# Rescheduling of attention events over the weight-piece slots, with reordered start-up loads and hi/lo splits

A Trainium2 kernel in raw Bass, reviewed for correctness before it was run.

## The reference

~~~python
import math
import jax, jax.numpy as jnp
from jax import lax
import numpy as np
D_MODEL = 1024
BATCH = 1
SEQ = 512
DEPTH = 2
H_A = 8
HD_A = 64
DILATED_PAIRS = ((128, 1), (512, 4), (2048, 16))
H_B = 8
HD_B = 64
H_C = 8
Q_LORA = 256
KV_LORA = 128
NOPE_C = 64
ROPE_C = 32
V_C = 64
ROPE_THETA = 10000.0
N_BRANCHES = 3
BRANCH_WIDTH = 512
N_BUCKETS = 32
MAX_DISTANCE = 2048
Q_BLOCK = 128
N_GROUPS = 4
EXPERTS_PER_GROUP = 4
N_EXPERTS = 16
TOP_K = 2
D_FF_EXPERT = 256
EPS = 1e-6
IN_SPLIT_SIZES = (3 * H_A * HD_A, 3 * H_B * HD_B, H_B, Q_LORA, KV_LORA, ROPE_C, N_BRANCHES * D_MODEL)
D_IN = 3 * H_A * HD_A + 3 * H_B * HD_B + H_B + Q_LORA + KV_LORA + ROPE_C + N_BRANCHES * D_MODEL
kernel_name = 'hybrid_dilated_fox_mla_hiermoe'
def rms_norm(x, g):
    xf = x.astype(jnp.float32)
    y = xf * lax.rsqrt(jnp.mean(xf * xf, axis=-1, keepdims=True) + EPS)
    return (y * g.astype(jnp.float32)).astype(x.dtype)
def t5_bucket(dist):
    max_exact = N_BUCKETS // 2
    log_ratio = np.log(np.maximum(dist, max_exact) / max_exact) / np.log(MAX_DISTANCE / max_exact)
    large = np.minimum(max_exact + (log_ratio * (N_BUCKETS - max_exact)).astype(np.int32), N_BUCKETS - 1)
    return np.where(dist < max_exact, dist, large).astype(np.int32)
def rope_tables(positions, dim):
    half = dim // 2
    inv_freq = ROPE_THETA ** (-jnp.arange(half, dtype=jnp.float32) / half)
    ang = positions.astype(jnp.float32)[..., None] * inv_freq
    return jnp.cos(ang)[:, :, None, :], jnp.sin(ang)[:, :, None, :]
def apply_rope(x, cos, sin):
    half = x.shape[-1] // 2
    x1, x2 = x[..., :half], x[..., half:]
    c, s = cos.astype(x.dtype), sin.astype(x.dtype)
    return jnp.concatenate([x1 * c - x2 * s, x1 * s + x2 * c], axis=-1)
def dilated_branch(q, k, v, rel_bias, window_sub, dil):
    b, s_len, h, hd = q.shape
    n_sub = s_len // dil
    nb = -(-n_sub // Q_BLOCK)
    pad_end = nb * Q_BLOCK - n_sub
    def to_sub(t):
        return t.reshape(b, n_sub, dil, h, hd).transpose(0, 2, 3, 1, 4)
    qs = jnp.pad(to_sub(q), ((0, 0), (0, 0), (0, 0), (0, pad_end), (0, 0))).reshape(b, dil, h, nb, Q_BLOCK, hd)
    def kv_blocks(t):
        t = jnp.pad(to_sub(t), ((0, 0), (0, 0), (0, 0), (Q_BLOCK, pad_end), (0, 0)))
        t = t.reshape(b, dil, h, nb + 1, Q_BLOCK, hd)
        return jnp.concatenate([t[:, :, :, :-1], t[:, :, :, 1:]], axis=4)
    kb, vb = kv_blocks(k), kv_blocks(v)
    qi = np.arange(Q_BLOCK)[:, None]
    km = np.arange(2 * Q_BLOCK)[None, :]
    dist = qi + Q_BLOCK - km
    band = (dist >= 0) & (dist <= window_sub)
    valid = band[None] & ((np.arange(nb)[:, None, None] > 0) | (km[None] >= Q_BLOCK))
    bias = rel_bias[t5_bucket(np.maximum(dist, 0) * dil)].astype(jnp.float32).transpose(2, 0, 1)
    scores = jnp.einsum('bchnqd,bchnkd->bchnqk', qs, kb, preferred_element_type=jnp.float32) / math.sqrt(hd)
    scores = jnp.where(valid, scores + bias[:, None], -jnp.inf)
    m = jnp.max(scores, axis=-1, keepdims=True)
    p = jnp.exp(scores - m)
    den = jnp.sum(p, axis=-1, keepdims=True)
    o = jnp.einsum('bchnqk,bchnkd->bchnqd', p.astype(v.dtype), vb, preferred_element_type=jnp.float32) / den
    lse = (m + jnp.log(den))[..., 0]
    o = o.reshape(b, dil, h, nb * Q_BLOCK, hd)[:, :, :, :n_sub].transpose(0, 3, 1, 2, 4).reshape(b, s_len, h, hd)
    lse = lse.reshape(b, dil, h, nb * Q_BLOCK)[:, :, :, :n_sub].transpose(0, 3, 1, 2).reshape(b, s_len, h)
    return o, lse
def dilated_mixture(q, k, v, rel_bias):
    outs, lses = [], []
    for window, dil in DILATED_PAIRS:
        o, lse = dilated_branch(q, k, v, rel_bias, window // dil, dil)
        outs.append(o)
        lses.append(lse)
    w = jax.nn.softmax(jnp.stack(lses, axis=0), axis=0)
    o = jnp.sum(jnp.stack(outs, axis=0) * w[..., None], axis=0)
    return o.astype(q.dtype)
def causal_block_attention(q, k, v, scale, log_decay_cum=None):
    b, h, s_len, _ = q.shape
    dv = v.shape[-1]
    nb = s_len // Q_BLOCK
    kpos = jnp.arange(s_len)
    def one_block(j):
        start = j * Q_BLOCK
        qb = lax.dynamic_slice_in_dim(q, start, Q_BLOCK, axis=2)
        s = jnp.einsum('bhqd,bhkd->bhqk', qb, k, preferred_element_type=jnp.float32) * scale
        if log_decay_cum is not None:
            cq = lax.dynamic_slice_in_dim(log_decay_cum, start, Q_BLOCK, axis=2)
            s = s + cq[..., :, None] - log_decay_cum[..., None, :]
        qpos = start + jnp.arange(Q_BLOCK)
        s = jnp.where(kpos[None, :] <= qpos[:, None], s, -jnp.inf)
        p = jax.nn.softmax(s, axis=-1)
        return jnp.einsum('bhqk,bhkd->bhqd', p.astype(v.dtype), v)
    out = lax.map(one_block, jnp.arange(nb))
    return jnp.moveaxis(out, 0, 2).reshape(b, h, s_len, dv)
def hierarchical_moe(xn, w_rg, b_rg, w_re, b_re, w_g, w_u, w_d):
    b, s_len, d = xn.shape
    t = xn.reshape(-1, d)
    g_logits = jnp.einsum('td,dg->tg', t, w_rg, preferred_element_type=jnp.float32) + b_rg.astype(jnp.float32)
    p_group = jax.nn.softmax(g_logits, axis=-1)
    pg_top, g_idx = lax.top_k(p_group, 1)
    e_logits = (jnp.einsum('td,de->te', t, w_re, preferred_element_type=jnp.float32)
                + b_re.astype(jnp.float32)).reshape(-1, N_GROUPS, EXPERTS_PER_GROUP)
    e_sel = jnp.einsum('tge,tg->te', e_logits, jax.nn.one_hot(g_idx[:, 0], N_GROUPS, dtype=jnp.float32))
    ev, e_idx = lax.top_k(e_sel, TOP_K)
    w_e = jax.nn.softmax(ev, axis=-1) * pg_top
    gid = g_idx * EXPERTS_PER_GROUP + e_idx
    gates = jnp.sum(jax.nn.one_hot(gid, N_EXPERTS, dtype=jnp.float32) * w_e[..., None], axis=1).astype(t.dtype)
    y = jnp.zeros_like(t)
    for e in range(N_EXPERTS):
        hid = jax.nn.silu(t @ w_g[e]) * (t @ w_u[e])
        y = y + gates[:, e:e + 1] * (hid @ w_d[e])
    return y.reshape(b, s_len, d)
def setup_inputs(seed: int = 0) -> dict:
    key = jax.random.key(seed)
    ks = jax.random.split(key, 26)
    f32 = jnp.float32
    L = DEPTH
    def dense(k, shape, fan_in):
        return jax.random.normal(k, shape, f32) * fan_in ** -0.5
    def gain(k, shape):
        return 1.0 + 0.05 * jax.random.normal(k, shape, f32)
    x = jax.random.normal(ks[0], (BATCH, SEQ, D_MODEL), f32)
    offset = jax.random.randint(ks[1], (BATCH, 1), 0, 4096, dtype=jnp.int32)
    positions = offset + jnp.arange(SEQ, dtype=jnp.int32)[None, :]
    return {
        'x': x,
        'positions': positions,
        'rel_bias': 0.1 * jax.random.normal(ks[2], (N_BUCKETS, H_A), f32),
        'norm_mix': gain(ks[3], (L, D_MODEL)),
        'w_in': dense(ks[4], (L, D_MODEL, D_IN), D_MODEL),
        'b_forget': 1.0 + 2.0 * jax.random.uniform(ks[5], (L, H_B), f32),
        'gq_a': gain(ks[6], (L, HD_A)),
        'gk_a': gain(ks[7], (L, HD_A)),
        'gq_b': gain(ks[8], (L, HD_B)),
        'gk_b': gain(ks[9], (L, HD_B)),
        'gq_c': gain(ks[10], (L, NOPE_C + ROPE_C)),
        'gk_c': gain(ks[11], (L, NOPE_C + ROPE_C)),
        'norm_cq': gain(ks[12], (L, Q_LORA)),
        'norm_ckv': gain(ks[13], (L, KV_LORA)),
        'w_uq': dense(ks[14], (L, Q_LORA, H_C * (NOPE_C + ROPE_C)), Q_LORA),
        'w_ukv': dense(ks[15], (L, KV_LORA, H_C * (NOPE_C + V_C)), KV_LORA),
        'w_branch': dense(ks[16], (L, N_BRANCHES, BRANCH_WIDTH, D_MODEL), BRANCH_WIDTH),
        'w_out': dense(ks[17], (L, D_MODEL, D_MODEL), D_MODEL),
        'norm_ffn': gain(ks[18], (L, D_MODEL)),
        'w_router_group': dense(ks[19], (L, D_MODEL, N_GROUPS), D_MODEL),
        'b_router_group': 0.01 * jax.random.normal(ks[20], (L, N_GROUPS), f32),
        'w_router_expert': dense(ks[21], (L, D_MODEL, N_EXPERTS), D_MODEL),
        'b_router_expert': 0.01 * jax.random.normal(ks[22], (L, N_EXPERTS), f32),
        'w_expert_gate': dense(ks[23], (L, N_EXPERTS, D_MODEL, D_FF_EXPERT), D_MODEL),
        'w_expert_up': dense(ks[24], (L, N_EXPERTS, D_MODEL, D_FF_EXPERT), D_MODEL),
        'w_expert_down': dense(ks[25], (L, N_EXPERTS, D_FF_EXPERT, D_MODEL), D_FF_EXPERT),
    }
def reference(x, positions, rel_bias, norm_mix, w_in, b_forget, gq_a, gk_a, gq_b, gk_b, gq_c, gk_c,
              norm_cq, norm_ckv, w_uq, w_ukv, w_branch, w_out, norm_ffn, w_router_group, b_router_group,
              w_router_expert, b_router_expert, w_expert_gate, w_expert_up, w_expert_down):
    b, s_len, d = x.shape
    cos, sin = rope_tables(positions, ROPE_C)
    split_points = [int(i) for i in np.cumsum(IN_SPLIT_SIZES)[:-1]]
    for l in range(DEPTH):
        xn = rms_norm(x, norm_mix[l])
        h = xn @ w_in[l]
        ha, hb, hf, hcq, hckv, hkr, hg = jnp.split(h, split_points, axis=-1)
        qa, ka, va = [t.reshape(b, s_len, H_A, HD_A) for t in jnp.split(ha, 3, axis=-1)]
        o_a = dilated_mixture(rms_norm(qa, gq_a[l]), rms_norm(ka, gk_a[l]), va, rel_bias)
        o_a = o_a.reshape(b, s_len, BRANCH_WIDTH)
        qb, kb, vb = [t.reshape(b, s_len, H_B, HD_B).transpose(0, 2, 1, 3) for t in jnp.split(hb, 3, axis=-1)]
        log_f = jax.nn.log_sigmoid(hf.astype(jnp.float32) + b_forget[l].astype(jnp.float32))
        cum = jnp.cumsum(log_f, axis=1).transpose(0, 2, 1)
        o_b = causal_block_attention(rms_norm(qb, gq_b[l]), rms_norm(kb, gk_b[l]), vb, 1.0 / math.sqrt(HD_B), cum)
        o_b = o_b.transpose(0, 2, 1, 3).reshape(b, s_len, BRANCH_WIDTH)
        qc = (rms_norm(hcq, norm_cq[l]) @ w_uq[l]).reshape(b, s_len, H_C, NOPE_C + ROPE_C)
        kvc = (rms_norm(hckv, norm_ckv[l]) @ w_ukv[l]).reshape(b, s_len, H_C, NOPE_C + V_C)
        q_nope = rms_norm(qc[..., :NOPE_C], gq_c[l][:NOPE_C])
        q_rope = apply_rope(rms_norm(qc[..., NOPE_C:], gq_c[l][NOPE_C:]), cos, sin)
        k_nope = rms_norm(kvc[..., :NOPE_C], gk_c[l][:NOPE_C])
        vc = kvc[..., NOPE_C:]
        k_rope = apply_rope(rms_norm(hkr, gk_c[l][NOPE_C:])[:, :, None, :], cos, sin)
        q_full = jnp.concatenate([q_nope, q_rope], axis=-1).transpose(0, 2, 1, 3)
        k_full = jnp.concatenate([k_nope, jnp.broadcast_to(k_rope, (b, s_len, H_C, ROPE_C))], axis=-1).transpose(0, 2, 1, 3)
        o_c = causal_block_attention(q_full, k_full, vc.transpose(0, 2, 1, 3), 1.0 / math.sqrt(NOPE_C + ROPE_C))
        o_c = o_c.transpose(0, 2, 1, 3).reshape(b, s_len, BRANCH_WIDTH)
        branches = jnp.stack([o_a, o_b, o_c], axis=2)
        proj = jnp.einsum('bsgc,gcd->bsgd', branches, w_branch[l])
        gates = jax.nn.sigmoid(hg.reshape(b, s_len, N_BRANCHES, d))
        x = x + jnp.sum(gates * proj, axis=2) @ w_out[l]
        x = x + hierarchical_moe(rms_norm(x, norm_ffn[l]), w_router_group[l], b_router_group[l],
                                 w_router_expert[l], b_router_expert[l], w_expert_gate[l],
                                 w_expert_up[l], w_expert_down[l])
    return x
_drawn_inputs = setup_inputs
def setup_inputs(seed=0):
    import zlib
    import numpy as np
    out = dict(_drawn_inputs(seed))
    spreads = {}
    factors = {'gq_a': 3.174, 'gk_c': 4.558, 'b_router_group': 2.984, 'b_router_expert': 3.836}
    for name, (base, spread) in spreads.items():
        noise = np.random.default_rng([zlib.crc32(name.encode()), seed]).standard_normal(out[name].shape)
        drawn = base * np.exp(spread * noise) if base else spread * noise
        out[name] = __import__('jax').numpy.asarray(drawn.astype(out[name].dtype))
    for name, factor in factors.items():
        out[name] = (out[name] * factor).astype(out[name].dtype)
    return out
~~~

## The kernel before

This version passed the check below.

Parts that the change does not touch are left out, as marked.

~~~python
from contextlib import ExitStack
import math
import numpy as np
import concourse.bass as bass
from concourse import mybir
F32 = mybir.dt.float32
F32R = mybir.dt.float32r
BF16 = mybir.dt.bfloat16
I32 = mybir.dt.int32
ALU = mybir.AluOpType
ACT = mybir.ActivationFunctionType
AX_X = mybir.AxisListType.X
P = 128
D = 1024
SEQ = 512
DEPTH = 2
KD = D // P
NT = SEQ // P
H = 8
HD = 64
BW = H * HD
NOPE, ROPE = 64, 32
QH = NOPE + ROPE
HALF = ROPE // 2
Q_LORA, KV_LORA = 256, 128
N_BUCKETS, MAX_DISTANCE = 32, 2048
DILATED_PAIRS = ((128, 1), (512, 4), (2048, 16))
NG, EG, NE, FF = 4, 4, 16, 256
EPS = 1e-6
MASKED = -1.0e30
COL_SMALL = 6 * BW
N_SMALL = H + Q_LORA + KV_LORA + ROPE
COL_GATE = COL_SMALL + N_SMALL
LEAD = 2
NCH = 23
RAW, HL = 4, 3
BIAS_LEN = SEQ + P
def shape_constants():
# ... lines 39 to 52 left out
    tri = (j >= p).astype(np.float32)
    mask = np.where(j <= p + SEQ - P, 0.0, MASKED).astype(np.float32)
    sel = np.zeros((3 * 32, H, P), np.float32)
    for h in range(H):
        sel[[h, 32 + h, 64 + h], h] = -scale
    freq = np.broadcast_to(np.float32(10000.0) ** (-np.arange(HALF, dtype=np.float32) / HALF), (P, HALF))
    first = np.broadcast_to(np.arange(4, 0, -1, dtype=np.float32), (P, 4))
    return {"ident": np.eye(P, dtype=np.float32), "hot": hot, "tri": tri, "mask": mask,
            "sel": sel.reshape(96, H * P), "freq": np.ascontiguousarray(freq, np.float32),
            "first": np.ascontiguousarray(first),
            "erow": np.ascontiguousarray(np.broadcast_to(np.arange(NE, dtype=np.float32), (P, NE))),
            "tok_id": np.tile(np.arange(SEQ, dtype=np.float32).reshape(NT, P).T, (1, 2)),
            "iota": np.ascontiguousarray(np.broadcast_to(np.arange(P, dtype=np.float32), (P, P)))}
GROUPS = [("qk", 0, KD, BW), ("qk", 1, KD, BW), ("v", 0, KD, BW), ("small", 0, KD, N_SMALL),
          ("qk", 2, KD, BW), ("qk", 3, KD, BW), ("v", 1, KD, BW),
          ("uq", 0, 2, 4 * QH), ("uq", 1, 2, 4 * QH), ("gate", 0, KD, 512), ("branch", 0, 4, 512),
          ("ukv", 0, 1, 512), ("ukv", 1, 1, 512), ("gate", 1, KD, 512), ("branch", 1, 4, 512)]
for _b in (1, 2):
    for _c in (0, 1):
        GROUPS += [("gate", 2 * _b + _c, KD, 512), ("branch", 2 * _b + _c, 4, 512)]
GROUPS += [("out", 0, KD, 512), ("out", 1, KD, 512)]
PIECES = [(g, k) for g, grp in enumerate(GROUPS) for k in range(grp[2])]
NP_ = len(PIECES)
START = {g: min(s for s, pc in enumerate(PIECES) if pc[0] == g) for g in range(len(GROUPS))}
END = {g: START[g] + GROUPS[g][2] - 1 for g in START}
GID = {(n, i): g for g, (n, i, _, _) in enumerate(GROUPS)}
OUT0 = START[GID["out", 0]]
MERGED_TURN = {OUT0 - 2: range(0, KD // 2), OUT0 + 2: range(KD // 2, KD)}
PAIRS = [(b, qt, c) for b in range(3) for qt in range(NT) for c in range(H // 2)]
PAIR_SLOT = []
_s = END[GID["v", 0]] + 1
for _b, _qt, _c in PAIRS:
    PAIR_SLOT.append(_s)
    _s += 1 if _b > 0 and _qt == 0 else 2
PAIR_SLOT.append(_s)
EVENTS = {}
for _p, (_b, _qt, _c) in enumerate(PAIRS):
    _s, _next = PAIR_SLOT[_p], PAIR_SLOT[_p + 1]
    EVENTS.setdefault((_s, 1), []).append(("scores", _p))
    EVENTS.setdefault((_next, 0) if _next == _s + 1 else (_s + 1, 2), []).append(("turn", 2 * _p))
    EVENTS.setdefault((_next, 0) if _next == _s + 1 else (_s + 1, 3), []).append(("turn", 2 * _p + 1))
    EVENTS.setdefault((_next, 2), []).append(("weigh", _p))
POSTS = [("qk", 0), ("qk", 1), ("qk", 2), ("qk", 3), ("uq", 0), ("uq", 1), ("ukv", 0), ("ukv", 1)]
POST_AT = {GID[p]: j for j, p in enumerate(POSTS)}
POST_PE = {}
POST_LAG = {"qk": 7, "uq": 9, "ukv": 7}
for _j, _p in enumerate(POSTS):
    _e = END[GID[_p]] + POST_LAG[_p[0]] + (3 if _p == ("uq", 1) else 1 if _p == ("ukv", 1) else 0)
    POST_PE.setdefault(_e, []).append((_j, (0, 1)))
    POST_PE.setdefault(_e + 1, []).append((_j, (2, 3)))
def posts_done(j, n):
    return j + 1 if j < 4 else 4 + NT * (j - 4) + n + 1
SMALL_END = END[GID["small", 0]]
C_TR = {SMALL_END + 9: [("cum",)], SMALL_END + 12: [("C", 0)], SMALL_END + 13: [("C", 1)],
        SMALL_END + 14: [("C", 2)]}
O_SLOT = {}
for _p, (_b, _qt, _c) in enumerate(PAIRS):
    if _c == H // 2 - 1:
        O_SLOT.setdefault(PAIR_SLOT[_p + 1], []).append((_b, _qt))
def turn_order():
    order = {}
    for s in range(OUT0):
        for key in turns_of(s):
            order[key] = len(order)
    return order
def turns_of(s):
    keys = list(C_TR.get(s, []))
    for j, toks in POST_PE.get(s, []):
        keys += [("Q", j, t) for t in toks]
    return keys
TURN = turn_order()
SOFT = {0: 1.0 / math.sqrt(HD), 1: 1.0 / math.sqrt(HD), 2: 1.0 / math.sqrt(QH)}
def build(nc, t):
    ctx = ExitStack()
    with ctx:
        def sb(name, shape, dt=F32):
            return ctx.enter_context(nc.sbuf_tensor(name, shape, dt))
        def sem(name):
            return ctx.enter_context(nc.semaphore(name))
        bank = [ctx.enter_context(nc.psum_tensor(f"bank{i}", [P, 512], F32)) for i in range(8)]
        acc, sc_bank, turn, o_bank = bank[0:4], bank[4:6], bank[6], bank[7]
        with nc.sbuf_tensor("x_rows", [P, NT, D], F32) as x_rows:
            pass
# ... lines 136 to 162 left out
        cT = [oT1[:, :, 0, :], oT1[:, :, 1, :], cT_kv[:, :, 0, :]]
        ident = sb("ident", [P, P])
        tri = gate_t[:, 0, :]
        mask = sb("mask", [P, SEQ])
# ... lines 167 to 233 left out
        xn_dram = nc.dram_tensor("xn_dram", [SEQ, D], F32, kind="Internal").ap()
        yslots = nc.dram_tensor("yslots", [P, NCH, D], F32, kind="Internal").ap()
        hot = head_odd[0:N_BUCKETS + 1, :, :].rearrange("p b c -> p (b c)")[:, 0:BIAS_LEN]
        biasT = squares[0:H, :, :].rearrange("p a b -> p (a b)")[:, 0:BIAS_LEN]
        bias_dram = nc.dram_tensor("bias_dram", [H, 16, BIAS_LEN], F32, kind="Internal")
        OV = ["w", "x", "idx", "hi", "lo", "used", "turned", "xhi", "xT", "th", "silu", "hid", "hturned", "hhi",
              "hT", "y0", "y1", "out"]
        NAMES = ["gcol_in", "gains_in", "bias_in", "x_again", "hi_ready", "lo_ready", "piece_used", "acc_done",
# ... lines 242 to 251 left out
        RAW_SEMS = [sem(f"raw_in{i}") for i in range(RAW)]
# ... lines 253 to 258 left out
        S = {n: sem(n) for n in NAMES}
# ... lines 260 to 269 left out
        x_in = [sem(f"x_in{n}") for n in range(NT)]
        ident_in, table_in, const_in, bias_mm, bias_sb, bias_out, rope_ready, set_ready, rope_steps = (
            sem(n) for n in ("ident_in", "table_in", "const_in", "bias_mm", "bias_sb", "bias_out",
                             "rope_ready", "set_ready", "rope_steps"))
        N_CONST = 6
        sel_in, slots_set = sem("sel_in"), sem("slots_set")
        pool_c = sem("pool_c")
        LO_TURN = {}
        for key in sorted(TURN, key=TURN.get):
            if key[0] == "C":
                LO_TURN[key] = len(LO_TURN)
        block = ctx.enter_context(nc.Block())
        N_GAINS = 8 + 4 + 2 + 3 + 2 + 1
        n_gate = sum(grp[0] == "gate" for grp in GROUPS)
        n_units = 2 * len(PAIRS)
        PER_LAYER = {
# ... lines 286 to 447 left out
        def turn_chunk_rows(src, inc):
            for b in range(2):
                for k in range(4):
                    mm = nc.tensor.transpose(xg_bank[b][:, k * P:(k + 1) * P],
                                             src[:, (4 * b + k) * P:(4 * b + k + 1) * P], ident[:])
                mm.then_inc(inc, 1)
        def turn_hidden(inc):
            for k in range(2):
                mm = nc.tensor.transpose(hid_bank[:, k * P:(k + 1) * P], hid[:, k * P:(k + 1) * P], ident[:])
            mm.then_inc(inc, 1)
        def chunk_T(x_, half, b):
# ... lines 459 to 656 left out
        def experts_dve(dve, layer):
# ... lines 658 to 697 left out
            if layer + 1 < DEPTH:
                now[0] = layer + 1
                for i in range(LEAD):
                    split_lo(i, width_of(i))
                now[0] = layer
# ... lines 703 to 838 left out
            step(ts(r1[:, 9, :], r1[:, 9, :], 0.5, None, ALU.mult))
            step(tt(r1[:, 10, :], r1[:, 9, :], r1[:, 5, :], ALU.mult))
        @block.sync
        def _(sp):
            def load_gcol(layer):
                with nc.allow_non_contiguous_dma(reason="gains as columns"):
                    sp.dma_start(gcol[:, 0:KD], t["norm_mix"].rearrange("l (k p) -> l p k", p=P)[layer])\
                        .then_inc(gcol_in, 16)
            def load_piece(i):
                if i >= RAW or now[0]:
                    sp.wait_ge(lo_ready, of(lo_ready, max(0, i - RAW + 1)))
                g, k = PIECES[i]
                w_in = t["w_in"][now[0]]
                name, idx, _, width = GROUPS[g]
                dst = raw[:, i % RAW, 0:width]
                if name in ("qk", "v", "small", "gate"):
                    col = {"qk": [0, BW, 3 * BW, 4 * BW], "v": [2 * BW, 5 * BW], "small": [COL_SMALL],
                           "gate": [COL_GATE + 512 * c for c in range(6)]}[name][idx]
                    src = w_in[k * P:(k + 1) * P, col:col + width]
                elif name == "uq":
                    src = t["w_uq"][now[0]][k * P:(k + 1) * P, idx * width:(idx + 1) * width]
                elif name == "ukv":
                    src = t["w_ukv"][now[0]][:, idx * 512:(idx + 1) * 512]
                elif name == "branch":
                    b, c = idx // 2, idx % 2
                    src = t["w_branch"].rearrange("l g c d -> l (g c) d")[now[0]][
                        b * BW + k * P:b * BW + (k + 1) * P, c * 512:(c + 1) * 512]
                else:
                    src = t["w_out"][now[0]][k * P:(k + 1) * P, idx * 512:(idx + 1) * 512]
                sp.dma_start(dst, src).then_inc(RAW_SEMS[i % RAW], 16)
            def load_bias(q):
                sp.dma_start(bias_a[16 * q:16 * (q + 1), :, :], skew(bias_dram, q)).then_inc(bias_in, 16)
            load_gcol(0)
            sp.dma_start(ident[:], t["ident"]).then_inc(ident_in, 16)
            for i in range(RAW):
                load_piece(i)
            sp.wait_ge(set_ready, 1)
            sp.dma_start(relb[0:N_BUCKETS, :], t["rel_bias"]).then_inc(table_in, 16)
            sp.dma_start(hot, t["hot"]).then_inc(table_in, 16)
            sp.dma_start(freq[:], t["freq"]).then_inc(const_in, 16)
            with nc.allow_non_contiguous_dma(reason="512 positions, once"):
                sp.dma_start(pos_i[:], t["positions"].rearrange("b (n p) -> p (b n)", p=P)).then_inc(const_in, 16)
            sp.dma_start(mask[:], t["mask"]).then_inc(const_in, 16)
            sp.dma_start(first[:], t["first"]).then_inc(const_in, 16)
            sp.dma_start(erow[:], t["erow"]).then_inc(const_in, 16)
            sp.dma_start(tok_id[:], t["tok_id"]).then_inc(const_in, 16)
            load_piece(RAW)
            load_piece(RAW + 1)
            sp.wait_ge(bias_sb, 2)
            sp.dma_start(bias_dram[:], biasT.unsqueeze(1).broadcast_to([H, 16, BIAS_LEN])).then_inc(bias_out, 16)
            for layer in range(DEPTH):
                now[0] = layer
                if layer:
                    for i in range(RAW, RAW + 2):
                        load_piece(i)
                    for n in range(NT):
                        sp.wait_ge(x_done, of(x_done, n + 1) - NT)
                        sp.dma_start(t["out"].rearrange("b (n p) d -> (b n) p d", p=P)[n], x_rows[:, n, :])\
                            .then_inc(x_moved, 16)
                for i in range(RAW + 2, NP_):
                    if 3 * RAW <= i < 3 * RAW + 8:
                        if i == 3 * RAW:
                            sp.wait_ge(bias_out, 16)
                            if layer:
                                sp.wait_ge(x_first, of(x_first, 0))
                        load_bias(i - 3 * RAW)
                    if i == END[GID["branch", 3]] + RAW:
# ... lines 906 to 940 left out
        def _(pe):
# ... lines 942 to 956 left out
            def tiles_turn(layer):
                pe.wait_ge(ident_in, 16)
                for n_t in range(NT):
                    if layer:
# ... lines 961 to 963 left out
                    for kt in range(KD):
                        mm = pe.transpose(wide_bank(0, kt)[:, n_t * P:(n_t + 1) * P],
                                          x_rows[:, n_t, kt * P:(kt + 1) * P], ident[:])
                        if n_t == NT - 1:
                            mm.then_inc(wide_done, 1)
            def wide_turn(w, kts=range(KD)):
                for kt in kts:
# ... lines 971 to 981 left out
                    for n_t in range(NT):
                        mm = pe.transpose(wide_bank(w, kt)[:, n_t * P:(n_t + 1) * P],
                                          rows[:, n_t, kt * P:(kt + 1) * P], ident[:])
                    mm.then_inc(wide_done, 1)
                    if w == 2 and kt >= 4:
                        router(kt - 4)
            def piece(s, toks):
# ... lines 989 to 1022 left out
                if toks[-1] == NT - 1 and k < nk - 1:
                    mm.then_inc(piece_used, 1)
            def scores(p):
                b, qt, c = PAIRS[p]
                w = P * (qt + 1)
# ... lines 1028 to 1047 left out
            def turn_probs(u):
                qt = PAIRS[u // 2][1]
                pe.wait_ge(scaled, of(scaled, u + 1))
                for kt in range(qt + 1):
                    mm = pe.transpose(sc_bank[u % 2][:, kt * P:(kt + 1) * P],
                                      prob[:, u % 2, kt * P:(kt + 1) * P], ident[:])
                mm.then_inc(probs_turned, 1)
            def weigh(p):
                b, qt, c = PAIRS[p]
                v = (v_a, v_b, v_c)[b]
# ... lines 1058 to 1067 left out
                mm.then_inc(pv_done, 1)
            def attend(s, pos):
                for kind, n in EVENTS.get((s, pos), []):
                    if kind == "scores":
                        scores(n)
                    elif kind == "turn":
                        turn_probs(n)
                    else:
                        weigh(n)
            def other_turn(key):
                n = TURN[key]
                if n:
                    pe.wait_ge(turn_read, of(turn_read, n))
                if key[0] == "cum":
                    pe.wait_ge(fz_dve, of(fz_dve, 6))
                    for n_t in range(NT):
                        mm = pe.matmul(turn[0:96, n_t * P:SEQ], lf96[:, n_t, :], tri[:, 0:SEQ - n_t * P],
                                       start=(n_t == 0), stop=(n_t == NT - 1))
                elif key[0] == "C":
                    c0 = H + key[1] * P
                    pe.wait_ge(c_ready, of(c_ready, 1))
                    for n_t in range(NT):
                        mm = pe.transpose(turn[:, n_t * P:(n_t + 1) * P], small[:, n_t, c0:c0 + P], ident[:])
                else:
                    _, j, n_t = key
                    pe.wait_ge(post_done, of(post_done, posts_done(j, n_t)))
                    for c in range(4):
                        if j < 4:
                            mm = pe.transpose(turn[:, c * P:(c + 1) * P],
                                              head_rows[j % 2][:, n_t, c * P:(c + 1) * P], ident[:])
                        else:
                            mm = pe.transpose(turn[0:QH, c * P:(c + 1) * P],
                                              head_rows[j % 2][:, n_t, c * QH:(c + 1) * QH], ident[:])
                mm.then_inc(turn_done, 1)
            for layer in range(DEPTH):
                now[0] = layer
                tiles_turn(layer)
                for s in range(NP_):
                    if s == 2 and layer == 0:
                        bias_table()
                    if s in MERGED_TURN:
                        wide_turn(1, MERGED_TURN[s])
                    keys = turns_of(s)
                    for n in range(NT):
                        attend(s, n)
                        for key in keys[n // 2:n // 2 + 1] if n % 2 == 0 else []:
                            other_turn(key)
                        piece(s, (n,))
                    for key in keys[2:]:
                        other_turn(key)
                wide_turn(2)
                for k in range(4, KD):
                    router(k)
                pe.wait_ge(logits_copied, of(logits_copied, 1))
                for n in range(NT):
                    mm = pe.transpose(sc_bank[1][:, n * 32:n * 32 + NG + NE], lgT[:, n * P:(n + 1) * P],
                                      ident[0:NG + NE, 0:NG + NE])
                mm.then_inc(logits_turned, 1)
                experts_pe(pe)
        @block.scalar
        def _(act):
            def square_rows(w, n, layer):
                if w == 1:
                    sums_read(act, GID["out", 1], n)
                elif layer:
                    act.wait_ge(x_done, of(x_done, n + 1) - NT)
                else:
                    act.wait_ge(x_in[n], 16)
                cols = slice(512 if w == 1 else 0, D)
                act.activation(rows[:, n, cols], x_rows[:, n, cols], ACT.Square, accum_out=ssx[:, n:n + 1])\
                    .then_inc(sum_ready, 1)
            def square_left():
                for n in range(NT):
                    sums_read(act, GID["out", 0], n)
                    act.wait_ge(wide_done, of(wide_done, 2 * KD))
                    act.activation(rows[:, n, 0:512], x_rows[:, n, 0:512], ACT.Square, accum_out=ssh[:, n:n + 1])\
                        .then_inc(sum_ready, 1)
            for n in range(NT):
                act.dma_start(x_rows[:, n, :], t["x"].rearrange("b (n p) d -> (b n) p d", p=P)[n]).then_inc(x_in[n], 16)
            def bias_rows():
                act.wait_ge(bias_mm, 2)
                half = BIAS_LEN // 2
                for c in range(2):
                    act.activation(biasT[:, c * half:(c + 1) * half], bank[6 + c][0:H, 0:half], ACT.Copy)\
                        .then_inc(bias_sb, 1)
            def rope_tables():
                act.wait_ge(rope_ready, 1)
                act.activation(sinT[:], rope_t[:, 0, 0:NT * HALF].rearrange("p (n f) -> p n f", n=NT), ACT.Sin)\
                    .then_inc(rope_steps, 1)
                act.activation(cosT[:], rope_t[:, 1, 0:NT * HALF].rearrange("p (n f) -> p n f", n=NT), ACT.Sin)\
                    .then_inc(rope_steps, 1)
            def wide_hi_of(w, kts=range(KD)):
                for kt in kts:
                    act.wait_ge(wide_done, of(wide_done, KD * w + kt + 1))
                    if w == 0 and kt == 0:
                        act.wait_ge(gcol_in, of(gcol_in, 16))
                        if now[0]:
                            act.wait_ge(y_done, of(y_done, 0))
                    if kt == 0 and w == 1 and now[0] == 0:
                        act.wait_ge(slots_set, 16)
                    if kt == 0 and w:
                        multiplied(act, END[GID["gate", 5]] if w == 1 else NP_ - 1)
                    scale = (gcol[:, kt:kt + 1], 0.5, 1.0)[w]
                    act.activation(xT[:, 0, kt, :], wide_bank(w, kt)[:], ACT.Copy, scale=scale).then_inc(wide_hi, 1)
            def expo(u):
                w = P * (PAIRS[u // 2][1] + 1)
                act.wait_ge(shifted, of(shifted, u + 1))
                act.activation(prob[:, u % 2, 0:w], prob[:, u % 2, 0:w], ACT.Exp, scale=-1.0,
                               bias=nmax[:, u % 2:u % 2 + 1],
                               accum_out=den[:, u % 2:u % 2 + 1]).then_inc(probs_ready, 1)
            def probs_turn(u):
                w = P * (PAIRS[u // 2][1] + 1)
                act.wait_ge(probs_turned, of(probs_turned, u + 1))
# ... lines 1181 to 1190 left out
            def turned(key):
                act.wait_ge(turn_done, of(turn_done, TURN[key] + 1))
                if key[0] == "cum":
                    act.activation(cum[:], turn[0:96, :], ACT.Copy).then_inc(turn_read, 1)
                elif key[0] == "C":
                    act.wait_ge(sum_ready, of(sum_ready, NT))
                    if now[0]:
                        act.wait_ge(x_moved, 16 * NT * now[0])
                    act.activation(cT[key[1]][:, 0, :], turn[:], ACT.Copy, scale=gc[:, key[1]:key[1] + 1])\
                        .then_inc(turn_hi, 1)
                else:
                    _, j, n_t = key
                    ts = slice(n_t * P, (n_t + 1) * P)
                    if j < 4:
                        dst = (qT_a, kT_a, qT_b, kT_b)[j][:, :, ts]
                        act.activation(dst, turn[:].rearrange("p (c s) -> p c s", c=4), ACT.Copy,
                                       scale=ghead[:, j:j + 1]).then_inc(turn_read, 1)
                    else:
                        if n_t == 0:
                            act.wait_ge(pv_done, of(pv_done, 4 * NT))
                        full = q_c if j < 6 else kT_c
                        dst = full[0:QH, 4 * (j % 2):4 * (j % 2) + 4, ts]
                        act.activation(dst, turn[0:QH, :].rearrange("p (c s) -> p c s", c=4), ACT.Copy,
                                       scale=ghead[0:QH, 4 + (j - 4) // 2:5 + (j - 4) // 2]).then_inc(turn_read, 1)
            def squares_of(j):
                width = (512, 4 * QH, 512)[(j - 2) // 2 if j >= 4 else 0]
                for n in range(NT):
                    m = 4 * j + n
                    act.wait_ge(rows_copied, of(rows_copied, m + 1))
                    if m == 0 and now[0] == 0:
                        act.wait_ge(bias_out, 16)
                    if m >= 2:
                        act.wait_ge(sq_summed, of(sq_summed, m - 1))
                    if m == 8:
                        act.wait_ge(cum_split, of(cum_split, 1))
                    act.activation(squares[:, m % 2, 0:width], head_rows[j % 2][:, n, 0:width], ACT.Square)\
                        .then_inc(sq_ready, 1)
                if j >= 6:
                    if j == 6:
                        act.wait_ge(pv_done, of(pv_done, 4 * NT))
                    for n in range(NT):
                        act.activation(v_c[:, n, 256 * (j - 6):256 * (j - 5)].rearrange("p (h c) -> p h c", h=4),
                                       head_rows[j % 2][:, n, :].rearrange("p (h c) -> p h c", h=4)[:, :, NOPE:],
                                       ACT.Copy).then_inc(v_copied, 1)
            for layer in range(DEPTH):
                now[0] = layer
                if layer:
                    for i in range(LEAD):
                        split_hi(i, width_of(i))
                wide_hi_of(0)
                if layer == 0:
                    for i in range(LEAD):
                        split_hi(i, width_of(i))
                for s in range(NP_):
                    if 1 <= s <= NT:
                        square_rows(0, s - 1, layer)
                    if s == 3 and layer == 0:
                        bias_rows()
                    if s == 6 and layer == 0:
                        rope_tables()
                    if s == END[GID["qk", 0]]:
                        act.wait_ge(gains_in, of(gains_in, 16 * N_GAINS))
                        act.wait_ge(scale_ready, of(scale_ready, 1))
                    if s in MERGED_TURN:
                        wide_hi_of(1, MERGED_TURN[s])
                    if s == END[GID["out", 0]] + 3:
                        square_left()
                    for _, n in EVENTS.get((s, 0), []):
                        probs_turn(n)
                    if s:
                        g = PIECES[s - 1][0]
                        if END[g] == s - 1 and GROUPS[g][0] == "gate":
                            for n in range(NT):
                                act.wait_ge(acc_done, of(acc_done, 4 * g + n + 1))
                                if GROUPS[g][1]:
                                    act.wait_ge(branch_ready, of(branch_ready, 4 * (GROUPS[g][1] - 1) + n + 1))
                                act.activation(gate_t[:, n, :], acc[n][:], ACT.Tanh, scale=rsh[:, n:n + 1])\
                                    .then_inc(gate_read, 1)
                    if s + LEAD < NP_:
                        split_hi(s + LEAD, width_of(s + LEAD))
                    for key in turns_of(s)[0:1]:
                        turned(key)
                    for pos in range(1, NT):
                        for kind, n in EVENTS.get((s, pos), []):
                            if kind == "scores":
                                expo(2 * n)
                                expo(2 * n + 1)
                            elif kind == "turn":
                                probs_turn(n)
                    for key in turns_of(s)[1:]:
                        turned(key)
                    for b, qt in O_SLOT.get(s, []):
                        heads_hi(b, qt)
                    for g, j in POST_AT.items():
                        if s == END[g] + 2:
                            squares_of(j)
                    if s == SMALL_END + 2:
                        act.wait_ge(small_copied, of(small_copied, NT))
                        act.wait_ge(sq_summed, of(sq_summed, 8))
                        for c, (c0, c1) in enumerate(((H, H + Q_LORA), (H + Q_LORA, H + Q_LORA + KV_LORA),
                                                      (H + Q_LORA + KV_LORA, N_SMALL))):
                            for n in range(NT):
                                m = NT * c + n
                                if m >= 4:
                                    act.wait_ge(csq_ready, of(csq_ready, m - 3))
                                act.activation(squares[:, (m % 4) // 2, 256 * (m % 2):256 * (m % 2) + c1 - c0], small[:, n, c0:c1], ACT.Square,
                                               accum_out=ssc[:, c, n:n + 1]).then_inc(csq_ready, 1)
                        act.wait_ge(fz_dve, of(fz_dve, 2))
                        act.activation(fz[:, 2, :], fz[:, 1, :], ACT.Exp, scale=-1.0).then_inc(fz_act, 1)
                        act.wait_ge(fz_act, of(fz_act, 1))
                        act.activation(fz[:, 3, :], fz[:, 2, :], ACT.Ln, bias=1.0).then_inc(fz_act, 1)
                act.activation(wrh[:], wr[:], ACT.Copy).then_inc(wr_split, 1)
                for n in range(NT):
                    square_rows(1, n, layer)
                wide_hi_of(2)
                act.wait_ge(router_done, of(router_done, 1))
                act.activation(lgT, sc_bank[0][0:NG + NE, :], ACT.Copy).then_inc(logits_copied, 1)
# ... lines 1308 to 1316 left out
        def _(dve):
# ... lines 1318 to 1323 left out
            def rope_angles():
# ... lines 1325 to 1330 left out
                ROUND = 1.5 * 2.0 ** 23
# ... lines 1332 to 1339 left out
                LIM = 3.1415925
# ... lines 1341 to 1343 left out
            def scaled_rows():
                dve.wait_ge(scale_ready, of(scale_ready, 2))
                dve.wait_ge(experts_const, of(experts_const, 48))
                for n in range(NT):
                    nc.vector.scalar_tensor_tensor(out=rows[:, n, :], in0=x_rows[:, n, :], scalar=rsx[:, n:n + 1],
                                                   in1=grow, op0=ALU.mult, op1=ALU.mult).then_inc(rows_ready, 1)
            def wide_lo_of(w, kts=range(KD)):
                for kt in kts:
                    dve.wait_ge(wide_hi, of(wide_hi, KD * w + kt + 1))
# ... lines 1353 to 1380 left out
            def turned_lo(key):
                dve.wait_ge(turn_hi, of(turn_hi, LO_TURN[key] + 1))
                k = key[1]
                nc.vector.scalar_tensor_tensor(out=cT[k][:, 1, :], in0=turn[:], scalar=gc[:, k:k + 1],
                                               in1=cT[k][:, 0, :].bitcast(F32), op0=ALU.mult,
                                               op1=ALU.subtract).then_inc(turn_read, 1)
# ... lines 1387 to 1428 left out
                    if n == 0 and idx == 0:
                        dve.wait_ge(x_again, of(x_again, 16 * NT))
                    nc.vector.tensor_tensor(x_rows[:, n, cs], x_rows[:, n, cs], src, ALU.add).then_inc(acc_read, 1)
            def after_read(g, n):
                name, idx, _, _ = GROUPS[g]
                if name not in ("qk", "uq", "ukv", "v", "small", "branch"):
                    return
                if name == "branch" and idx >= 2:
                    dve.wait_ge(merged, of(merged, 4 * (idx - 2) + n + 1))
                sums_read(dve, g, n)
                s_ = {"v": v_copied, "small": small_copied, "branch": branch_ready}.get(name, rows_copied)
                dve.sem_inc(s_, 1)
            def sums_of(j):
                name = POSTS[j][0]
                ssq = ssq2[:, j % 2]
                for n in range(NT):
                    m = 4 * j + n
                    dve.wait_ge(sq_ready, of(sq_ready, m + 1))
                    if n == 0 and j >= 2:
                        dve.wait_ge(post_done, of(post_done, posts_done(j - 2, NT - 1)))
                    sq = squares[:, m % 2, :]
                    if name == "qk":
                        nc.vector.tensor_reduce(ssq[:, n, :], sq.rearrange("p (h c) -> p h c", h=H), AX_X, ALU.add)\
                            .then_inc(sq_summed, 1)
                    elif name == "uq":
                        v = sq[:, 0:4 * QH].rearrange("p (h c) -> p h c", h=4)
                        nc.vector.tensor_reduce(ssq[:, n, 0:4], v[:, :, 0:NOPE], AX_X, ALU.add)
                        nc.vector.tensor_reduce(ssq[:, n, 4:8], v[:, :, NOPE:], AX_X, ALU.add).then_inc(sq_summed, 1)
                    else:
                        v = sq.rearrange("p (h c) -> p h c", h=4)
                        nc.vector.tensor_reduce(ssq[:, n, 0:4], v[:, :, 0:NOPE], AX_X, ALU.add).then_inc(sq_summed, 1)
            for layer in range(DEPTH):
                now[0] = layer
                wide_lo_of(0)
                if layer == 0:
                    for i in range(LEAD):
                        split_lo(i, width_of(i))
                for s in range(NP_):
                    if s == 4 and layer == 0:
                        rope_angles()
                    if s == OUT0:
                        for n in range(NT):
                            read_group(PIECES[s - 1][0], n)
                        dve.wait_ge(merged, of(merged, 16))
                        for n in range(NT):
                            dve.sem_inc(rows_ready, 1)
                    if s in MERGED_TURN:
                        wide_lo_of(1, MERGED_TURN[s])
                    g = PIECES[s - 1][0] if s else None
                    ended = s and s != OUT0 and END[g] == s - 1 and GROUPS[g][0] != "gate"
                    pair = [n for pos in range(NT) for kind, n in EVENTS.get((s, pos), []) if kind == "scores"]
                    if ended:
                        read_group(g, 0)
                        read_group(g, 1)
                    for p in pair:
                        shift(2 * p)
                    if ended:
                        read_group(g, 2)
                    for p in pair:
                        shift(2 * p + 1)
                    if ended:
                        read_group(g, 3)
                        for n in range(NT):
                            after_read(g, n)
                    for key in turns_of(s):
                        if key in LO_TURN:
                            turned_lo(key)
                    for b, qt in O_SLOT.get(s, []):
                        heads_lo(b, qt)
                    if s + LEAD < NP_:
                        split_lo(s + LEAD, width_of(s + LEAD))
                    for p in pair:
                        scale(p)
# ... lines 1502 to 1535 left out
                scaled_rows()
                wide_lo_of(2)
                route(dve)
                experts_dve(dve, layer)
# ... lines 1540 to 1654 left out
_INS = ["x", "positions", "rel_bias", "norm_mix", "w_in", "b_forget", "gq_a", "gk_a", "gq_b", "gk_b", "gq_c", "gk_c",
        "norm_cq", "norm_ckv", "w_uq", "w_ukv", "w_branch", "w_out", "norm_ffn", "w_router_group", "b_router_group",
        "w_router_expert", "b_router_expert", "w_expert_gate", "w_expert_up", "w_expert_down"]
def kernel(**inputs):
# ... lines 1659 to 1666 left out
    for name, a in given.items():
        arrays[f"in_{name}_dram"] = a
        t[name] = nc.dram_tensor(f"in_{name}_dram", a.shape, _mybir.dt.from_np(a.dtype), kind="ExternalInput").ap()
    t["out"] = nc.dram_tensor("out_0_dram", (1, SEQ, D), _mybir.dt.float32, kind="ExternalOutput").ap()
# ... lines 1671 to 1674 left out
~~~

## The change

The change moves each head pair's scores to the start of its slot and puts both probability transposes at one position. The previous pair's weighing moves to the start of the next pair's slot, so each engine gets its attention work earlier. Only the first query tile of the third branch keeps one-slot pairs; all other pairs take two slots. At start-up the identity load moves to the Activation queue, and the first weight splits are interleaved with the splits of the transposed x, so that the first pieces are ready sooner.

~~~diff
--- before.py
+++ after.py
@@ -82,17 +82,18 @@
 PAIR_SLOT = []
 _s = END[GID["v", 0]] + 1
 for _b, _qt, _c in PAIRS:
     PAIR_SLOT.append(_s)
-    _s += 1 if _b > 0 and _qt == 0 else 2
+    _s += 1 if _b == 2 and _qt == 0 else 2
 PAIR_SLOT.append(_s)
 EVENTS = {}
 for _p, (_b, _qt, _c) in enumerate(PAIRS):
     _s, _next = PAIR_SLOT[_p], PAIR_SLOT[_p + 1]
-    EVENTS.setdefault((_s, 1), []).append(("scores", _p))
-    EVENTS.setdefault((_next, 0) if _next == _s + 1 else (_s + 1, 2), []).append(("turn", 2 * _p))
-    EVENTS.setdefault((_next, 0) if _next == _s + 1 else (_s + 1, 3), []).append(("turn", 2 * _p + 1))
-    EVENTS.setdefault((_next, 2), []).append(("weigh", _p))
+    _turn = (_s, 3) if _next == _s + 1 else (_s + 1, 2)
+    EVENTS.setdefault((_s, 0), []).append(("scores", _p))
+    EVENTS.setdefault(_turn, []).append(("turn", 2 * _p))
+    EVENTS.setdefault(_turn, []).append(("turn", 2 * _p + 1))
+    EVENTS.setdefault((_next, 0), []).append(("weigh", _p))
 POSTS = [("qk", 0), ("qk", 1), ("qk", 2), ("qk", 3), ("uq", 0), ("uq", 1), ("ukv", 0), ("ukv", 1)]
 POST_AT = {GID[p]: j for j, p in enumerate(POSTS)}
 POST_PE = {}
 POST_LAG = {"qk": 7, "uq": 9, "ukv": 7}
@@ -868,9 +869,8 @@
                 sp.dma_start(dst, src).then_inc(RAW_SEMS[i % RAW], 16)
             def load_bias(q):
                 sp.dma_start(bias_a[16 * q:16 * (q + 1), :, :], skew(bias_dram, q)).then_inc(bias_in, 16)
             load_gcol(0)
-            sp.dma_start(ident[:], t["ident"]).then_inc(ident_in, 16)
             for i in range(RAW):
                 load_piece(i)
             sp.wait_ge(set_ready, 1)
             sp.dma_start(relb[0:N_BUCKETS, :], t["rel_bias"]).then_inc(table_in, 16)
@@ -1108,11 +1108,11 @@
                     if s in MERGED_TURN:
                         wide_turn(1, MERGED_TURN[s])
                     keys = turns_of(s)
                     for n in range(NT):
-                        attend(s, n)
                         for key in keys[n // 2:n // 2 + 1] if n % 2 == 0 else []:
                             other_turn(key)
+                        attend(s, n)
                         piece(s, (n,))
                     for key in keys[2:]:
                         other_turn(key)
                 wide_turn(2)
@@ -1141,8 +1141,9 @@
                     sums_read(act, GID["out", 0], n)
                     act.wait_ge(wide_done, of(wide_done, 2 * KD))
                     act.activation(rows[:, n, 0:512], x_rows[:, n, 0:512], ACT.Square, accum_out=ssh[:, n:n + 1])\
                         .then_inc(sum_ready, 1)
+            act.dma_start(ident[:], t["ident"]).then_inc(ident_in, 16)
             for n in range(NT):
                 act.dma_start(x_rows[:, n, :], t["x"].rearrange("b (n p) d -> (b n) p d", p=P)[n]).then_inc(x_in[n], 16)
             def bias_rows():
                 act.wait_ge(bias_mm, 2)
@@ -1236,12 +1237,13 @@
                 now[0] = layer
                 if layer:
                     for i in range(LEAD):
                         split_hi(i, width_of(i))
-                wide_hi_of(0)
-                if layer == 0:
-                    for i in range(LEAD):
+                for i in range(LEAD):
+                    wide_hi_of(0, (2 * i, 2 * i + 1))
+                    if layer == 0:
                         split_hi(i, width_of(i))
+                wide_hi_of(0, range(2 * LEAD, KD))
                 for s in range(NP_):
                     if 1 <= s <= NT:
                         square_rows(0, s - 1, layer)
                     if s == 3 and layer == 0:
@@ -1254,10 +1256,8 @@
                     if s in MERGED_TURN:
                         wide_hi_of(1, MERGED_TURN[s])
                     if s == END[GID["out", 0]] + 3:
                         square_left()
-                    for _, n in EVENTS.get((s, 0), []):
-                        probs_turn(n)
                     if s:
                         g = PIECES[s - 1][0]
                         if END[g] == s - 1 and GROUPS[g][0] == "gate":
                             for n in range(NT):
@@ -1269,9 +1269,9 @@
                     if s + LEAD < NP_:
                         split_hi(s + LEAD, width_of(s + LEAD))
                     for key in turns_of(s)[0:1]:
                         turned(key)
-                    for pos in range(1, NT):
+                    for pos in range(NT):
                         for kind, n in EVENTS.get((s, pos), []):
                             if kind == "scores":
                                 expo(2 * n)
                                 expo(2 * n + 1)
@@ -1458,12 +1458,13 @@
                         v = sq.rearrange("p (h c) -> p h c", h=4)
                         nc.vector.tensor_reduce(ssq[:, n, 0:4], v[:, :, 0:NOPE], AX_X, ALU.add).then_inc(sq_summed, 1)
             for layer in range(DEPTH):
                 now[0] = layer
-                wide_lo_of(0)
-                if layer == 0:
-                    for i in range(LEAD):
+                for i in range(LEAD):
+                    wide_lo_of(0, (2 * i, 2 * i + 1))
+                    if layer == 0:
                         split_lo(i, width_of(i))
+                wide_lo_of(0, range(2 * LEAD, KD))
                 for s in range(NP_):
                     if s == 4 and layer == 0:
                         rope_angles()
                     if s == OUT0:
~~~

## The check

The check is the build for the chip, then a run in the instruction-level simulator with its race detector on. The run must end, and the outputs must be finite and agree with the reference within bounds. The ways it can end:

A. it passes
B. a data race: two accesses to the same memory (SBUF, PSUM or DRAM) that nothing orders, a PSUM bank conflict among them
C. a semaphore race: a wait that different increments can meet, or an increment or clear that is not ordered with a wait and can change what the wait sees
D. deadlock or hang: instructions wait on each other for ever, whether the build finds the cycle, the simulator stops, or the run times out
E. NaN or inf turns up in an output or on the way
F. wrong values: finite, but they differ from the reference by more than the check allows
G. a read of memory that was never written or still holds another tile's data, or an access out of bounds
H. the build refuses the kernel: no space, an operand or instruction that the hardware rules do not allow, or a check of the builder such as low-precision accumulation
I. the chip stops the program with an error

## The review, before the run

**Slot numbers.** GROUPS gives NP_ = 150, with `v 0` ending at 23. Pairs therefore start at slot 24. Branch 0 takes 24–55 and branch 1 now takes 56–87. Branch 2 takes 88–91 in single slots, then 92–115, and its last weigh is at 116. `branch 4` starts at 118, so the outputs still come in time. `kT_c` is turned by slot 82, well before 88.

**Event order on PE.** `weigh(p)` is appended to `(_next, 0)` before `scores(p+1)` is. The order is therefore scores p, turns, weigh p, scores p+1. The score banks and `o_bank` keep their producers and consumers, and the counting waits do not depend on positions. For two-slot pairs the transposes at `(s+1, 2)` follow `scale(p)`, which DVE issues in slot s. That is safe.

**Other turns first.** `other_turn(keys[0])` already preceded the scores, which were at position 1. ACT serves `turns_of(s)[0:1]` before its events. For `keys[0]` no new wait arises there.

**Accumulator banks.** DVE interleaves `read_group` with the shifts. Scores at position 0 are issued before `piece(s, (0,))`, so `shift(2p)` cannot hold up the reads that later pieces need.

**Start-up.** `ident` has its own buffer and a single 16-increment, still awaited by `pe.wait_ge(ident_in, 16)`. ACT and DVE interleave in the same order: wide 0–1, split 0, wide 2–3, split 1, wide 4–7. `wide_hi` and `hi_ready` are separate counts, and the transposes in `tiles_turn` do not wait on any weight split. That is safe.

**One-slot pairs.** These deserve the least trust. `_turn = (_s, 3)` puts the transposes in the same slot as the scores; before, they were at `(_next, 0)`. Slot 88 belongs to pair 32 = (2, 0, 0), units 64 and 65. `O_SLOT[PAIR_SLOT[_p + 1]]` for pair 31 also places heads (1, 3) in slot 88. The engines' programs there are:

- PE: `weigh(31)`, `scores(32)`, three token tiles of piece 88, then `turn_probs(64)`. That call waits with `pe.wait_ge(scaled, of(scaled, u + 1))`.
- DVE: `shift(64)`, `shift(65)`, `heads_lo(1, 3)`, `split_lo(90)`, and only then `scale(32)`, the source of `scaled`.
- ACT: `expo(64)`, `expo(65)`, then `probs_turn(64)` from the `range(NT)` event loop, which waits with `act.wait_ge(probs_turned, of(probs_turned, u + 1))`. `heads_hi(1, 3)` comes after that whole loop.

`heads_lo` is not shown. A low part is the value minus its high part, and every visible sibling waits for the high part (`turned_lo` on `turn_hi`, `wide_lo_of` on `wide_hi`). `heads_lo(1, 3)` must therefore wait for `heads_hi(1, 3)`.

This closes a cycle. PE waits for `scale(32)` on DVE, which stands behind `heads_lo(1, 3)`. That waits for `heads_hi(1, 3)` on ACT, which stands behind `probs_turn(64)`. That waits for PE's `turn_probs(64)`. Each engine runs its program in order, so nothing can pass.

The old schedule escaped this. It put the transposes in the following slot, where ACT served them at the slot's top. In slot 88's counterpart ACT ran `expo` but no `probs_turn` before `heads_hi`, and DVE could go on to `scale`.

The other single slots, 89–91, hold no heads. The heads (2, 0) fall in slot 92, a two-slot pair whose transposes are in 93. One bad slot is enough, and layer 0 reaches it.

**Races and memory.** Attention now ends four slots later, at 116. The omitted SP code after `END[GID["branch", 3]] + RAW` could depend on the old end; a wait there on the last weigh would also be a stall. No newly unordered access shows in the visible lines.

**Numerics and build.** No operand, shape or arithmetic changes, and every event is still issued once.

Chances: A 5%, B 2%, C 1%, D 89%, E 0.5%, F 1%, G 0.5%, H 0.5%, I 0.5%.

Forecast: D

## The result

The version deadlocked.

~~~text
DeadlockException: Deadlock detected!
simulate(): machine quiescent with 22 timeline(s) still parked — deadlock:
  core 0 I-10870: parked on SemWait { wait: SyncWait { sync_type: semaphore, id: 237, ant_name: Some("probs_turned"), wait_mode: sem_ge_imm, wait_value: Some(65), wait_reg: None }, receive_overhead_ns: 8 }
  core 0 I-10872: parked on DeviceAcquire { device: Engine { engine: Activation, component: WAIT_STAGE }, role: OTHER, parts: DeviceParts { mask: 65535, mode: 0 } }
  core 0 I-10874: parked on DeviceAcquire { device: Engine { engine: Activation, component: WAIT_STAGE }, role: OTHER, parts: DeviceParts { mask: 65535, mode: 0 } }
  core 0 I-10876: parked on DeviceAcquire { device: Engine { engine: Activation, component: WAIT_STAGE }, role: OTHER, parts: DeviceParts { mask: 65535, mode: 0 } }
  core 0 I-14739: parked on SemWait { wait: SyncWait { sync_type: semaphore, id: 232, ant_name: Some("o_hi"), wait_mode: sem_ge_imm, wait_value: Some(8), wait_reg: None }, receive_overhead_ns: 7 }
  core 0 I-14741: parked on DeviceAcquire { device: Engine { engine: DVE, component: WAIT_STAGE }, role: OTHER, parts: DeviceParts { mask: 65535, mode: 0 } }
  core 0 I-18396: parked on SemWait { wait: SyncWait { sync_type: semaphore, id: 172, ant_name: Some("sum_ready"), wait_mode: sem_ge_imm, wait_value: Some(12), wait_reg: None }, receive_overhead_ns: 35 }
  core 0 I-18398: parked on DeviceAcquire { device: Engine { engine: Pool, component: WAIT_STAGE }, role: OTHER, parts: DeviceParts { mask: 65535, mode: 0 } }
  core 0 I-18400: parked on DeviceAcquire { device: Engine { engine: Pool, component: WAIT_STAGE }, role: OTHER, parts: DeviceParts { mask: 65535, mode: 0 } }
  core 0 I-18402: parked on DeviceAcquire { device: Engine { engine: Pool, component: WAIT_STAGE }, role: OTHER, parts: DeviceParts { mask: 65535, mode: 0 } }
  core 0 I-258: parked on SemWait { wait: SyncWait { sync_type: semaphore, id: 167, ant_name: Some("lo_ready"), wait_mode: sem_ge_imm, wait_value: Some(91), wait_reg: None }, receive_overhead_ns: 0 }
  core 0 I-3413: parked on DeviceAcquire { device: Engine { engine: PE, component: WAIT_STAGE }, role: OTHER, parts: DeviceParts { mask: 65535, mode: 0 } }
  core 0 I-3413: parked on SemWait { wait: SyncWait { sync_type: semaphore, id: 231, ant_name: Some("scaled"), wait_mode: sem_ge_imm, wait_value: Some(65), wait_reg: None }, receive_overhead_ns: 29 }
  core 0 I-3415: parked on DeviceAcquire { device: Engine { engine: PE, component: WAIT_STAGE }, role: OTHER, parts: DeviceParts { mask: 65535, mode: 0 } }
[cut]
~~~

## The repair

A later version passed the same check. Against the failing version:

~~~diff
--- before.py
+++ after.py
@@ -1271,22 +1271,23 @@
                     for key in turns_of(s)[0:1]:
                         turned(key)
                     for pos in range(NT):
                         for kind, n in EVENTS.get((s, pos), []):
                             if kind == "scores":
                                 expo(2 * n)
                                 expo(2 * n + 1)
                             elif kind == "turn":
                                 probs_turn(n)
+                        if pos == 0:
+                            for b, qt in O_SLOT.get(s, []):
+                                heads_hi(b, qt)
                     for key in turns_of(s)[1:]:
                         turned(key)
-                    for b, qt in O_SLOT.get(s, []):
-                        heads_hi(b, qt)
                     for g, j in POST_AT.items():
                         if s == END[g] + 2:
                             squares_of(j)
                     if s == SMALL_END + 2:
                         act.wait_ge(small_copied, of(small_copied, NT))
                         act.wait_ge(sq_summed, of(sq_summed, 8))
                         for c, (c0, c1) in enumerate(((H, H + Q_LORA), (H + Q_LORA, H + Q_LORA + KV_LORA),
                                                       (H + Q_LORA + KV_LORA, N_SMALL))):
                             for n in range(NT):
~~~

## Why

The deadlock is in slot 88 of layer 0. The line that causes it is `_turn = (_s, 3) if _next == _s + 1 else (_s + 1, 2)`. For a one-slot pair it puts the transposes in the same slot as that pair's scores.

**Slot numbers.** `v 0` ends at piece 23, so pairs start at slot 24. Branches 0 and 1 each take 16 × 2 slots, 24–55 and 56–87. Pair 32, which is (2, 0, 0) with units 64 and 65, takes slot 88 alone. Pair 31 ends the block (1, 3), and its `PAIR_SLOT[_p + 1]` is also 88, so `O_SLOT` puts that block's heads there.

**Code order in slot 88**
- PE: `weigh(31)`, `scores(32)`, the piece for tokens 0–2, then `turn_probs(64)`.
- ACT: `expo(64)`, `expo(65)`, then `probs_turn(64)`, all inside the event loop. `heads_hi(1, 3)` follows the loop.
- DVE: `shift(64)`, `shift(65)`, `heads_lo(1, 3)`, `split_lo(90)`, then `scale(32)`.

**The waits, against the tool's text**
- PE is parked on `scaled` at 65, which is u + 1 for unit 64. The increment comes from `scale(32)`, later in DVE's program than `heads_lo(1, 3)`.
- DVE is parked on `o_hi` at 8. Counting one per (b, qt) block, (1, 3) is the eighth, 4 + 3 + 1. Its source is `heads_hi(1, 3)`, later in ACT's program than `probs_turn(64)`.
- ACT is parked on `probs_turned` at 65. Its source is `turn_probs(64)`, where PE stands.

This is a closed cycle of three. SP's wait on `lo_ready` at 91 is a consequence: `max(0, i - RAW + 1)` gives 91 for piece 94, and the 91st low split is `split_lo(90)`, stuck behind `heads_lo`. Pool's wait on `sum_ready` at 12 fits the end of the layer (4 from each of the three square passes) and is also downstream.

**Why the old schedule ran.** The transposes of a one-slot pair lay at `(_next, 0)`. ACT served them at the top of the next slot, after this slot's `heads_hi`. When a block ends before a two-slot pair, the transposes fall in the next slot, so that case stays free of this cycle in the new schedule too.

**The repair.** It moves the `heads_hi` loop into the event loop under `if pos == 0:`. In slot 88 ACT then runs both `expo` calls, `heads_hi(1, 3)`, and only at position 3 `probs_turn(64)`. DVE passes `heads_lo`, reaches `scale(32)`, and PE's transposes can start. No wait is weakened or removed, so this cures the cycle and does not hide it. The deleted loop below `turned(key)` is the other half of the same move.

The start-up changes do not enter the cycle: the identity load on ACT and the interleaved splits. They stay in the repaired version, which passed. ACT's `for pos in range(NT)` also stays.

**Not settled.** The bodies of `heads_hi` and `heads_lo` are left out, so that `heads_hi` raises `o_hi` rests on the name, the count of 8 and the repair. Moving only `heads_lo` after `scale` on DVE might also break the cycle; that is not run.

## On a chip

The kernel would hang on a chip as well, most likely ending in an execution timeout; this was not run. The Trainium skill's architecture overview says that each engine has its own instruction stream and synchronizes only through semaphores, and its page on debugging hangs lists an unsatisfiable set of semaphore waits as a cause. PE's reordering pulls only weight loads ahead, and PE's part of the cycle is the transposes of `turn_probs(64)` behind their wait.

## The review in hindsight

The review was right, and its cycle is the one the tool reports: `scaled` at 65, `probs_turned` at 65, and DVE held in the heads' low part. The deciding step was to compute the slots. That showed two things meeting in slot 88: the heads of the block just ended, and a one-slot pair whose transposes no longer fall in the next slot. It then wrote out all three engines' programs for that slot.

The link through `heads_lo`, whose body is left out, was inferred from its visible siblings `turned_lo` and `wide_lo_of`. The tool's wait on `o_hi` at 8 supports it. The review also named the order on ACT, with `heads_hi` behind the whole event loop, and that is the order the repair changes.

## What to carry to other kernels

When a schedule table moves an event to an earlier slot, write out each engine's program for the slots where several kinds of work meet, and follow every wait to its source. Counts that all balance do not exclude a deadlock: here every event was still issued once, but in an order that closed a cycle over three engines. Look first at the irregular entries of the table, such as the shortened slots and the boundaries between blocks, because the regular slots can all be safe.
